# Expert phase: a spare page for one early weight piece, one piece fetched ahead, working tiles relocated, and the zero-filled first scatter removed

A Trainium2 kernel in raw Bass, reviewed for correctness before it was run.

## The reference

~~~python
import math
import jax, jax.numpy as jnp
from jax import lax
import numpy as np
D_MODEL = 1024
BATCH = 1
SEQ = 256
DEPTH = 1
MEM_LEN = 256
NORM_EPS = 1e-6
SSD_HEAD_DIM = 64
SSD_HEADS = D_MODEL // SSD_HEAD_DIM
SSD_INNER = SSD_HEADS * SSD_HEAD_DIM
SSD_GROUPS = 4
SSD_HEADS_PER_GROUP = SSD_HEADS // SSD_GROUPS
SSD_STATE = 128
SSD_CONV = 4
SSD_CHUNK = 128
SSD_CONV_CH = SSD_INNER + 2 * SSD_GROUPS * SSD_STATE
FOX_HEAD_DIM = 128
FOX_HEADS = D_MODEL // FOX_HEAD_DIM
FOX_INNER = FOX_HEADS * FOX_HEAD_DIM
Q_BLOCK = 128
N_BRANCH = 2
IN_SPLITS = (SSD_INNER, SSD_CONV_CH, SSD_HEADS, FOX_INNER, FOX_INNER, FOX_INNER, FOX_HEADS, N_BRANCH * D_MODEL)
IN_COLS = sum(IN_SPLITS)
X_HEADS = 4
X_HEAD_DIM = D_MODEL // X_HEADS
N_EXPERTS = 32
TOP_K = 4
D_EXPERT = D_MODEL
SWIGLU_ALPHA = 1.702
SWIGLU_LIMIT = 7.0
EXPERT_BLOCK = 128
kernel_name = 'hybrid_ssd_fox_moe_layer'
def rms_norm(x, g):
    xf = x.astype(jnp.float32)
    y = xf * lax.rsqrt(jnp.mean(xf * xf, axis=-1, keepdims=True) + NORM_EPS)
    return (y * g.astype(jnp.float32)).astype(x.dtype)
def causal_depthwise_conv(x, w, b):
    ch = x.shape[-1]
    y = lax.conv_general_dilated(x, w[:, None, :].astype(x.dtype), window_strides=(1,),
                                 padding=[(SSD_CONV - 1, 0)],
                                 dimension_numbers=('NWC', 'WIO', 'NWC'),
                                 feature_group_count=ch)
    return y + b
def ssd_branch(z, xbc, dt_raw, conv_w, conv_b, dt_bias, a_log, d_skip, norm_g):
    Bsz, S, _ = z.shape
    G, E, P, N, Lc = SSD_GROUPS, SSD_HEADS_PER_GROUP, SSD_HEAD_DIM, SSD_STATE, SSD_CHUNK
    nc = S // Lc
    xbc = jax.nn.silu(causal_depthwise_conv(xbc, conv_w, conv_b))
    xs, b_ssm, c_ssm = jnp.split(xbc, [SSD_INNER, SSD_INNER + G * N], axis=-1)
    dt = jax.nn.softplus(dt_raw.astype(jnp.float32) + dt_bias)
    a = -jnp.exp(a_log.astype(jnp.float32)) * dt
    X = xs.reshape(Bsz, nc, Lc, G, E, P)
    Xdt = X * dt.reshape(Bsz, nc, Lc, G, E, 1)
    Bc = b_ssm.reshape(Bsz, nc, Lc, G, N)
    Cc = c_ssm.reshape(Bsz, nc, Lc, G, N)
    a = a.reshape(Bsz, nc, Lc, G, E).transpose(0, 1, 3, 4, 2)
    a_cum = jnp.cumsum(a, axis=-1)
    diff = a_cum[..., :, None] - a_cum[..., None, :]
    causal = jnp.tril(jnp.ones((Lc, Lc), dtype=bool))
    decay_mat = jnp.exp(jnp.where(causal, diff, -jnp.inf))
    cb = jnp.einsum('bclgn,bcsgn->bcgls', Cc, Bc)
    y_diag = jnp.einsum('bcgels,bcsgep->bclgep', cb[:, :, :, None] * decay_mat, Xdt)
    decay_states = jnp.exp(a_cum[..., -1:] - a_cum)
    chunk_states = jnp.einsum('bclgn,bcgel,bclgep->bcgepn', Bc, decay_states, Xdt)
    chunk_decay = jnp.exp(a_cum[..., -1])
    def step(state, inp):
        dec, new = inp
        return dec[..., None, None] * state + new, state
    init = jnp.zeros((Bsz, G, E, P, N), jnp.float32)
    _, states_in = lax.scan(step, init, (chunk_decay.transpose(1, 0, 2, 3),
                                         chunk_states.transpose(1, 0, 2, 3, 4, 5).astype(jnp.float32)))
    states_in = states_in.transpose(1, 0, 2, 3, 4, 5)
    y_off = jnp.einsum('bclgn,bcgepn,bcgel->bclgep', Cc, states_in, jnp.exp(a_cum))
    y = y_diag + y_off + d_skip.reshape(G, E, 1) * X
    y = y.reshape(Bsz, S, G, E * P)
    gated = y * jax.nn.silu(z).reshape(Bsz, S, G, E * P)
    out = rms_norm(gated, norm_g.reshape(G, E * P))
    return out.reshape(Bsz, S, SSD_INNER).astype(z.dtype)
def fox_attention(q, k, v, log_f):
    Bsz, S, H, dh = q.shape
    nb = S // Q_BLOCK
    scale = dh ** -0.5
    c = jnp.cumsum(log_f, axis=1)
    c_keys = c.transpose(0, 2, 1)
    qb = q.reshape(Bsz, nb, Q_BLOCK, H, dh).transpose(1, 0, 2, 3, 4)
    cqb = c.reshape(Bsz, nb, Q_BLOCK, H).transpose(1, 0, 2, 3)
    kpos = jnp.arange(S)
    def block(args):
        qi, ci, i = args
        s = jnp.einsum('bqhd,bkhd->bhqk', qi, k).astype(jnp.float32) * scale
        s = s + ci.transpose(0, 2, 1)[..., None] - c_keys[:, :, None, :]
        qpos = i * Q_BLOCK + jnp.arange(Q_BLOCK)
        s = jnp.where(kpos[None, :] <= qpos[:, None], s, -jnp.inf)
        p = jax.nn.softmax(s, axis=-1)
        return jnp.einsum('bhqk,bkhd->bqhd', p.astype(v.dtype), v)
    out = lax.map(block, (qb, cqb, jnp.arange(nb)))
    return out.transpose(1, 0, 2, 3, 4).reshape(Bsz, S, H * dh)
def memory_cross_attention(u, mem_n, w_q, w_kv, w_o):
    Bsz, S, D = u.shape
    M = mem_n.shape[1]
    q = (u @ w_q).reshape(Bsz, S, X_HEADS, X_HEAD_DIM)
    kv = (mem_n @ w_kv).reshape(Bsz, M, 2, X_HEADS, X_HEAD_DIM)
    k, v = kv[:, :, 0], kv[:, :, 1]
    s = jnp.einsum('bshd,bmhd->bhsm', q, k).astype(jnp.float32) * (X_HEAD_DIM ** -0.5)
    p = jax.nn.softmax(s, axis=-1)
    o = jnp.einsum('bhsm,bmhd->bshd', p.astype(v.dtype), v).reshape(Bsz, S, X_HEADS * X_HEAD_DIM)
    return o @ w_o
def moe_ffn(u, w_router, b_router, w1, b1, w2, b2):
    Bsz, S, D = u.shape
    xf = u.reshape(-1, D)
    n_tok = xf.shape[0]
    logits = (xf @ w_router + b_router).astype(jnp.float32)
    top_vals, top_idx = lax.top_k(logits, TOP_K)
    gates = jax.nn.softmax(top_vals, axis=-1)
    nk = n_tok * TOP_K
    flat_e = top_idx.reshape(-1)
    flat_tok = jnp.arange(nk, dtype=jnp.int32) // TOP_K
    flat_w = gates.reshape(-1)
    order = jnp.argsort(flat_e)
    se = flat_e[order]
    counts = jnp.zeros((N_EXPERTS,), jnp.int32).at[flat_e].add(1)
    padded = (counts + EXPERT_BLOCK - 1) // EXPERT_BLOCK * EXPERT_BLOCK
    start = jnp.cumsum(counts) - counts
    pend = jnp.cumsum(padded)
    pstart = pend - padded
    dest = pstart[se] + (jnp.arange(nk, dtype=jnp.int32) - start[se])
    n_blocks = (nk + EXPERT_BLOCK - 1) // EXPERT_BLOCK + N_EXPERTS
    n_rows = n_blocks * EXPERT_BLOCK
    row_tok = jnp.full((n_rows,), n_tok, jnp.int32).at[dest].set(flat_tok[order])
    row_w = jnp.zeros((n_rows,), jnp.float32).at[dest].set(flat_w[order])
    blk_e = jnp.minimum(jnp.searchsorted(pend, jnp.arange(n_blocks, dtype=jnp.int32) * EXPERT_BLOCK,
                                         side='right'), N_EXPERTS - 1)
    x_pad = jnp.concatenate([xf, jnp.zeros((1, D), xf.dtype)], axis=0)
    x_rows = x_pad[row_tok].reshape(n_blocks, EXPERT_BLOCK, D)
    def expert_block(args):
        xb, e = args
        hgl = xb @ w1[e] + b1[e]
        glu = jnp.minimum(hgl[:, :D_EXPERT], SWIGLU_LIMIT)
        lin = jnp.clip(hgl[:, D_EXPERT:], -SWIGLU_LIMIT, SWIGLU_LIMIT)
        act = glu * jax.nn.sigmoid(SWIGLU_ALPHA * glu) * (lin + 1.0)
        return act @ w2[e] + b2[e]
    y_rows = lax.map(expert_block, (x_rows, blk_e)).reshape(n_rows, D)
    y_rows = y_rows * row_w[:, None].astype(y_rows.dtype)
    out = jax.ops.segment_sum(y_rows, row_tok, num_segments=n_tok + 1)[:n_tok]
    return out.reshape(Bsz, S, D).astype(u.dtype)
def hybrid_layer(h, mem, norm_mix_g, w_in, conv_w, conv_b, dt_bias, a_log, d_skip, ssd_norm_g,
                 w_ssd_branch, b_forget, w_fox_branch, b_gates, w_out, norm_cross_g, norm_mem_g,
                 w_cross_q, w_cross_kv, w_cross_o, norm_ffn_g, w_router, b_router,
                 w_expert_in, b_expert_in, w_expert_out, b_expert_out):
    Bsz, S, D = h.shape
    u = rms_norm(h, norm_mix_g)
    proj = u @ w_in
    cuts = np.cumsum(IN_SPLITS)[:-1].tolist()
    z, xbc, dt_raw, q, k, v, f_logit, gate_logit = jnp.split(proj, cuts, axis=-1)
    y_ssd = ssd_branch(z, xbc, dt_raw, conv_w, conv_b, dt_bias, a_log, d_skip, ssd_norm_g)
    log_f = jax.nn.log_sigmoid((f_logit + b_forget).astype(jnp.float32))
    hs = (Bsz, S, FOX_HEADS, FOX_HEAD_DIM)
    y_fox = fox_attention(q.reshape(hs), k.reshape(hs), v.reshape(hs), log_f)
    gates = jax.nn.sigmoid(gate_logit + b_gates.reshape(-1)).reshape(Bsz, S, N_BRANCH, D)
    merged = gates[:, :, 0] * (y_ssd @ w_ssd_branch) + gates[:, :, 1] * (y_fox @ w_fox_branch)
    h = h + merged @ w_out
    h = h + memory_cross_attention(rms_norm(h, norm_cross_g), rms_norm(mem, norm_mem_g),
                                   w_cross_q, w_cross_kv, w_cross_o)
    h = h + moe_ffn(rms_norm(h, norm_ffn_g), w_router, b_router,
                    w_expert_in, b_expert_in, w_expert_out, b_expert_out)
    return h
def setup_inputs(seed: int = 0) -> dict:
    key = jax.random.key(seed)
    ks = jax.random.split(key, 32)
    f32 = jnp.float32
    L = DEPTH
    def normal(k, shape, scale):
        return jax.random.normal(k, shape, f32) * scale
    def gain(k, shape):
        return 1.0 + 0.05 * jax.random.normal(k, shape, f32)
    dt0 = jnp.exp(jax.random.uniform(ks[6], (L, SSD_HEADS), f32, math.log(1e-3), math.log(1e-1)))
    return {
        'x': normal(ks[0], (BATCH, SEQ, D_MODEL), 1.0),
        'mem': normal(ks[1], (BATCH, MEM_LEN, D_MODEL), 1.0),
        'norm_mix_g': gain(ks[2], (L, D_MODEL)),
        'w_in': normal(ks[3], (L, D_MODEL, IN_COLS), D_MODEL ** -0.5),
        'conv_w': normal(ks[4], (L, SSD_CONV, SSD_CONV_CH), SSD_CONV ** -0.5),
        'conv_b': normal(ks[5], (L, SSD_CONV_CH), 0.02),
        'dt_bias': dt0 + jnp.log(-jnp.expm1(-dt0)),
        'a_log': jnp.log(jax.random.uniform(ks[7], (L, SSD_HEADS), f32, 1.0, 16.0)),
        'd_skip': gain(ks[8], (L, SSD_HEADS)),
        'ssd_norm_g': gain(ks[9], (L, SSD_INNER)),
        'w_ssd_branch': normal(ks[10], (L, SSD_INNER, D_MODEL), SSD_INNER ** -0.5),
        'b_forget': 2.0 + 0.5 * jax.random.normal(ks[11], (L, FOX_HEADS), f32),
        'w_fox_branch': normal(ks[12], (L, FOX_INNER, D_MODEL), FOX_INNER ** -0.5),
        'b_gates': normal(ks[13], (L, N_BRANCH, D_MODEL), 0.02),
        'w_out': normal(ks[14], (L, D_MODEL, D_MODEL), D_MODEL ** -0.5),
        'norm_cross_g': gain(ks[15], (L, D_MODEL)),
        'norm_mem_g': gain(ks[16], (L, D_MODEL)),
        'w_cross_q': normal(ks[17], (L, D_MODEL, X_HEADS * X_HEAD_DIM), D_MODEL ** -0.5),
        'w_cross_kv': normal(ks[18], (L, D_MODEL, 2 * X_HEADS * X_HEAD_DIM), D_MODEL ** -0.5),
        'w_cross_o': normal(ks[19], (L, X_HEADS * X_HEAD_DIM, D_MODEL), D_MODEL ** -0.5),
        'norm_ffn_g': gain(ks[20], (L, D_MODEL)),
        'w_router': normal(ks[21], (L, D_MODEL, N_EXPERTS), D_MODEL ** -0.5),
        'b_router': normal(ks[22], (L, N_EXPERTS), 0.01),
        'w_expert_in': normal(ks[23], (L, N_EXPERTS, D_MODEL, 2 * D_EXPERT), D_MODEL ** -0.5),
        'b_expert_in': normal(ks[24], (L, N_EXPERTS, 2 * D_EXPERT), 0.02),
        'w_expert_out': normal(ks[25], (L, N_EXPERTS, D_EXPERT, D_MODEL), D_EXPERT ** -0.5),
        'b_expert_out': normal(ks[26], (L, N_EXPERTS, D_MODEL), 0.02),
        'norm_final_g': gain(ks[27], (D_MODEL,)),
    }
def reference(x, mem, norm_mix_g, w_in, conv_w, conv_b, dt_bias, a_log, d_skip, ssd_norm_g,
              w_ssd_branch, b_forget, w_fox_branch, b_gates, w_out, norm_cross_g, norm_mem_g,
              w_cross_q, w_cross_kv, w_cross_o, norm_ffn_g, w_router, b_router,
              w_expert_in, b_expert_in, w_expert_out, b_expert_out, norm_final_g):
    h = x
    for l in range(DEPTH):
        h = hybrid_layer(h, mem, norm_mix_g[l], w_in[l], conv_w[l], conv_b[l], dt_bias[l], a_log[l],
                         d_skip[l], ssd_norm_g[l], w_ssd_branch[l], b_forget[l], w_fox_branch[l],
                         b_gates[l], w_out[l], norm_cross_g[l], norm_mem_g[l], w_cross_q[l],
                         w_cross_kv[l], w_cross_o[l], norm_ffn_g[l], w_router[l], b_router[l],
                         w_expert_in[l], b_expert_in[l], w_expert_out[l], b_expert_out[l])
    return rms_norm(h, norm_final_g)
_drawn_inputs = setup_inputs
def setup_inputs(seed=0):
    import zlib
    import numpy as np
    out = dict(_drawn_inputs(seed))
    spreads = {}
    factors = {'norm_cross_g': 3.188, 'b_expert_in': 5.777, 'b_expert_out': 6.636, 'b_gates': 3.649}
    for name, (base, spread) in spreads.items():
        noise = np.random.default_rng([zlib.crc32(name.encode()), seed]).standard_normal(out[name].shape)
        drawn = base * np.exp(spread * noise) if base else spread * noise
        out[name] = __import__('jax').numpy.asarray(drawn.astype(out[name].dtype))
    for name, factor in factors.items():
        out[name] = (out[name] * factor).astype(out[name].dtype)
    return out
~~~

## The kernel before

This version passed the check below.

Parts that the change does not touch are left out, as marked.

~~~python
from contextlib import ExitStack
import numpy as np
import concourse.bass as bass
from concourse import mybir
D = 1024
S = 256
P = 128
KT = D // P
TB = S // P
SSD_H, SSD_P = 16, 64
SSD_G = 4
FOX_H = 8
X_H, X_D = 4, 256
NE, TOPK = 32, 4
DE = 1024
SLOTS = 64
MAX_EXTRA = S // SLOTS - 1
MAX_ITEMS = NE + TOPK * S // SLOTS
NI = 64
CHUNKS = 3
BY_HALF = 21
LAST_TWO = CHUNKS * (NE - 2)
PIECES = CHUNKS * NE - 2
EPS = 1e-6
LIMIT, ALPHA = 7.0, 1.702
NO_SLOT = 4096.0
MASKED = -1e30
NO_LOGIT = -3e38
TABLES_AT = 2
FOX_SCALE = 128 ** -0.5
X_SCALE = X_D ** -0.5
C_Z, C_XBC, C_DT, C_Q, C_K, C_V, C_F, C_G = 0, 1024, 3072, 3088, 4112, 5136, 6160, 6168
def layer_program(nc, x, mem, norm_mix_g, w_in, conv_w, conv_b, dt_bias, a_log, d_skip, ssd_norm_g,
                  w_ssd, b_forget, w_fox, b_gates, w_out, norm_cross_g, norm_mem_g, w_cq, w_ckv, w_co,
                  norm_ffn_g, w_router, b_router, w_ein, b_ein, w_eout, b_eout, norm_final_g, out):
    f32, f32r, i32, u32 = mybir.dt.float32, mybir.dt.float32r, mybir.dt.int32, mybir.dt.uint32
    ALU = mybir.AluOpType
    ACT = mybir.ActivationFunctionType
    AX = mybir.AxisListType
    sums = nc.dram_tensor("sums", (SSD_H + FOX_H, S), f32, kind="Internal").ap()
    units = []
    def add(name, w, col0, *numbers):
# ... lines 43 to 59 left out
    NU = len(units)
    ON_ACT = {"xbc", "z", "q", "gate", "cq"}
    BY_TOKEN = {"v", "cv"}
# ... lines 63 to 67 left out
    SPLIT = {"u": 0, "yssd": 4, "mu": 8, "merged": 12, "u2": 16}
    SSD_FILL = {}
    for h_, n_ in zip((0, 1, 3, 4, 5, 7, 8, 9, 11, 12, 13, 15), range(12)):
        SSD_FILL[h_] = (("q", "k", "v")[n_ // 4], n_ % 4)
    FOX_FILL = {h_: ("gate", h_ + 1) for h_ in range(1, 7)} | {7: ("ssd", 0), 8: ("ssd", 1)}
    PJ = 3
    with ExitStack() as ctx:
        def sb(name, shape, dt=f32):
            return ctx.enter_context(nc.sbuf_tensor(name, shape, dt))
        def sem(name):
            return ctx.enter_context(nc.semaphore(name))
        PAGE = 2048
        arena = sb("arena", [P, 25 * PAGE])
        arena_at = nc.sbuf_base - 4 * 25 * PAGE
        def page(n, count=PAGE, at=0):
            return arena[:, n * PAGE + at:n * PAGE + at + count]
        def tiles(ap, n):
            return ap.rearrange("p (c t) -> p c t", c=n)
        def rounded(name, first, shape):
            return nc.alloc_sbuf_tensor_at(name, shape, f32r, offset=arena_at + 4 * PAGE * first)
        xin = tiles(page(0), TB)
        memin = tiles(page(1), TB)
        xb = tiles(page(2, 16 * 260), 16)
        cbm = tiles(page(4, 1536, 64), SSD_G)
        PT = page(4, 384, 64)
        xc = tiles(page(5, 2 * PAGE), 16)
        zs = tiles(page(8), KT)
        xdt = tiles(page(9), TB)
        qT, kT, V = tiles(page(0), KT), tiles(page(1), KT), tiles(page(7), TB)
        dm = [page(2, 384, 384 * j) for j in range(4)]
        ytmp = [page(3, 256, 256 * j) for j in range(2)]
        gate = tiles(page(2, 2 * PAGE), 16)
        merged = tiles(page(5), KT)
        mtmp = tiles(page(0), KT)
# ... lines 102 to 105 left out
        xPT = [page(21, 512, 1024 + 512 * j) for j in range(2)]
        w_raw = nc.alloc_sbuf_tensor_at("w_raw", [P, 2, KT, 256], f32, offset=arena_at + 4 * PAGE * 14)
        raw_w = [w_raw[:, j, :, :] for j in range(2)]
        w_hi = rounded("w_hi", 12, [P, 4, KT, P])
        w_lo = rounded("w_lo", 10, [P, 4, KT, P])
        splits = {}
        for name, first in (("A", 16), ("B", 18), ("C", 8)):
            splits[name] = [rounded(f"{name}_{part}", first + j, [P, KT, S]) for j, part in enumerate(("hi", "lo"))]
        A_, B_, C_ = splits["A"], splits["B"], splits["C"]
        muT = tiles(page(20), KT)
        sq = tiles(page(21), KT)
        hT = tiles(page(22), KT)
        xtok = tiles(page(22), TB)
        uT = tiles(page(23), KT)
        def w_at(at, n):
            return page(12, n, at)
        xgs, xgT, glu, sig, lin, actT, ys = (w_at(512 * j, 512) for j in range(7))
        sgT, sg = w_at(3584, 256), w_at(3840, 256)
        outsb = tiles(page(1), TB)
        late = page(24)
        fmask = late[:, 0:384]
        c_g = late[:, 384:512]
        late_at = arena_at + 4 * 24 * PAGE
        acT = late[0:24, 512:512 + S]
        head_sums = tiles(page(18, 2 * PAGE), SSD_H)
        fox_sums = tiles(page(23), FOX_H)
        wdf = late[:, 768:1024].rearrange("p (k n) -> p k n", k=KT)
        prow = late[:, 1024:1152]
        prow2 = late[0:16, 1152:1280]
        raw, sp, af = (tiles(late[:, at:at + 48], TB) for at in (1280, 1328, 1376))
        dt = tiles(late[:, 1424:1456], TB)
        alog, dall = late[:, 1456:1472], late[:, 1472:1488]
        dsk, bdf = late[:, 1488:1496], late[:, 1496:1520]
        W_AT = (0, 2, 4, 6, 8, 10, 14, 16, 18, 20, 23)
# ... lines 140 to 197 left out
        ps = ctx.enter_context(nc.psum_tensor("ps", [P, 8, 512], f32))
        CW, CB, G_MIX, G_CROSS, G_MEM, G_FFN, G_SSD, B_GATE = 0, 64, 80, 88, 96, 104, 112, 120
# ... lines 200 to 238 left out
            sem("lg_psum"), sem("top_ready"), sem("ex_ready"), sem("msk_ready"))
        cnt_psum, extra_ready, off_psum, posm_ready, ptr_psum, ptr_ready = (
            sem("cnt_psum"), sem("extra_ready"), sem("off_psum"), sem("posm_ready"),
            sem("ptr_psum"), sem("ptr_ready"))
        table_ready, item_psum, item_ready, meta_ready = (
            sem("table_ready"), sem("item_psum"), sem("item_ready"), sem("meta_ready"))
        ld_b1, ld_b2 = sem("ld_b1"), sem("ld_b2")
        b1_rounded, b1_ready = sem("b1_rounded"), sem("b1_ready")
        ld_g = sem("ld_g")
        e_loaded = [sem(f"e_loaded{b}") for b in range(len(W_AT))]
        last_loaded = [[sem(f"last_loaded{b}_{k}") for k in range(4)] for b in range(2)]
        e_used, first_page = sem("e_used"), sem("first_page")
        sel_ready, sg_ready, selb_ready = sem("sel_ready"), sem("sg_ready"), sem("selb_ready")
        h_psum, glu_ready, sig_ready, act_ready = (sem("h_psum"), sem("glu_ready"),
                                                   sem("sig_ready"), sem("act_ready"))
        xg_psum, xg_copied, xgt_psum, xgt_ready = (sem("xg_psum"), sem("xg_copied"),
                                                   sem("xgt_psum"), sem("xgt_ready"))
        sgt_psum, sgt_ready, at_psum, at_ready = (sem("sgt_psum"), sem("sgt_ready"),
                                                  sem("at_psum"), sem("at_ready"))
        y_psum, y_ready = sem("y_psum"), sem("y_ready")
        f_inverse, f_ahead = sem("f_inverse"), sem("f_ahead")
        acc_done, f_sq, f_root, out_ready, stored = (sem("acc_done"), sem("f_sq"), sem("f_root"),
                                                     sem("out_ready"), sem("stored"))
        def e_at(n):
            last = CHUNKS * (NE - 2)
            if n < last:
                return n // CHUNKS, n % CHUNKS
            return ((NE - 2, 0), (NE - 2, 1), (NE - 1, 0), (NE - 1, 1), (NE - 2, 2), (NE - 1, 2))[n - last]
        def e_source(n, h):
            i, s = e_at(n)
            if s < 2:
                return w_ein[0, i, 512 * s:512 * (s + 1), :].rearrange("(p h c) n -> p h (c n)", h=2, c=2)[:, h, :]
            return w_eout[0, i].rearrange("(p h c) n -> p h (c n)", h=2, c=4)[:, h, :]
        def e_slot(n, h):
            m = 2 * n + h
            return m % 11 if m < 22 else 2 * ((n + 4) % 5) + h
        def e_half(n, h):
            return page(W_AT[e_slot(n, h)], 2 * PAGE)
        def e_free(n, h):
            i, s = e_at(n)
            if s == 0:
                return e_used, 4 * i + h + 1
            if h:
                return (h_psum, y_psum)[s - 1], i + 1
            return e_used, 4 * i + 2 + s
        def by_half(n):
            return n < BY_HALF or n >= LAST_TWO
        filled, loads = [0] * 11, {}
        for n_ in range(CHUNKS * NE):
            for h_ in range(2):
                b_ = e_slot(n_, h_) - (0 if by_half(n_) else h_)
                if n_ < PIECES and (h_ == 0 or by_half(n_)):
                    filled[b_] += 32 if 2 * n_ + h_ <= 12 else 16
                loads[n_, h_] = (e_loaded[b_], filled[b_])
        def whole(engine, expert, s, quad):
            to = page(W_AT[2 * quad], 4 * PAGE)
            if s < 2:
                source = w_ein[0, expert, 512 * s:512 * (s + 1), :].rearrange("(p c) n -> p (c n)", c=4)
            else:
                source = w_eout[0, expert].rearrange("(p c) n -> p (c n)", c=8)
            engine.dma_start(to, source).then_inc(e_loaded[2 * quad], 16)
        block = ctx.enter_context(nc.Block())
        @block.sync
        def _(sp_):
            for half in range(2):
                cols = slice(512 * half, 512 * (half + 1))
                sp_.dma_start(xin[:, :, cols], x[0][:, cols].rearrange("(b p) d -> p b d", p=P)).then_inc(ld_xs[half], 16)
            def load(u):
                if u >= 2:
                    sp_.wait_ge(w_lo_ready, 2 * (u - 1))
                sp_.dma_start(raw_w[u % 2], units[u][2].rearrange("(k p) n -> p k n", p=P)).then_inc(w_loaded[u % 2], 16)
            def piece(m, k):
                n, h, cols = m // 2, m % 2, slice(PAGE * k, PAGE * (k + 1))
                sp_.dma_start(e_half(n, h)[:, cols], e_source(n, h)[:, cols]).then_inc(e_loaded[e_slot(n, h)], 16)
            load(0)
            load(1)
# ... lines 315 to 332 left out
            for u in range(unit("out", 3), unit("cv", 1)):
                load(u)
                if ahead:
                    if ahead[0] == (10, 0):
                        sp_.wait_ge(a_lo_ready, SPLIT["u2"] + 4)
                    piece(*ahead.pop(0))
            load(unit("cv", 1))
            sp_.wait_ge(w_done, 2 * unit("cq", 3) + 2)
            piece(4, 0)
            load(unit("cv", 2))
            piece(4, 1)
            for u in range(unit("cv", 3), unit("co", 2)):
                load(u)
            sp_.wait_ge(x_psum, X_H)
            piece(9, 0)
            piece(3, 0)
            sp_.wait_ge(w_done, 2 * unit("cv", 3) + 2)
            piece(8, 0)
            load(unit("co", 2))
            piece(8, 1)
            load(unit("co", 3))
            sp_.wait_ge(xo_psum, X_H)
            piece(3, 1)
            sp_.wait_ge(w_lo_ready, 2 * (NU - 1))
            piece(6, 0)
            sp_.wait_ge(w_lo_ready, 2 * NU)
            piece(6, 1)
            sp_.wait_ge(w_done, 2 * (NU - 1))
            piece(5, 0)
            sp_.wait_ge(w_done, 2 * NU)
            piece(5, 1)
            for k in range(2):
                piece(7, k)
            sp_.wait_ge(ms_psum, 2)
            piece(9, 1)
            sp_.dma_start(gfin, norm_final_g.partition_broadcast(P)).then_inc(ld_g, 16)
            owner = {e_slot(m // 2, m % 2): m for m in range(11)}
            for n in range(CHUNKS, CHUNKS * NE):
                for h in range(2):
                    m = 2 * n + h
                    if m < 11:
                        continue
                    b = e_slot(n, h)
                    was, owner[b] = owner[b], m
                    if m in (11, 12):
                        sp_.wait_ge(first_page, m - 10)
                        piece(m, 0)
                        sp_.wait_ge(*e_free(0, m - 11))
                        piece(m, 1)
                        continue
                    if by_half(n) or h:
                        sp_.wait_ge(*e_free(was // 2, was % 2))
                    if n >= PIECES:
                        for k in range(2):
                            cols = slice(PAGE * k, PAGE * (k + 1))
                            sp_.dma_start(e_half(n, h)[:, cols], e_source(n, h)[:, cols]).then_inc(last_loaded[n - PIECES][2 * h + k], 16)
                    elif by_half(n):
                        sp_.dma_start(e_half(n, h), e_source(n, h)).then_inc(e_loaded[b], 16)
                    elif h:
                        whole(sp_, *e_at(n), b // 2)
                if n == 5 * CHUNKS:
                    sp_.wait_ge(item_psum, 1)
                    sp_.dma_start(b2[0:NE, :], b_eout[0]).then_inc(ld_b2, 16)
            sp_.wait_ge(meta_ready, 1)
            sp_.wait_ge(item_ready, 1)
            n_items = sp_.value_load(meta[0:1, NI:NI + 1], min_val=NE, max_val=MAX_ITEMS)
            with sp_.If(n_items > NE):
                with sp_.Fori(NE, n_items) as i:
                    e = sp_.value_load(meta[0:1, bass.ds(i, 1)], min_val=0, max_val=NE - 1)
                    sp_.wait_ge(y_psum, i)
                    for s in range(CHUNKS):
                        whole(sp_, e, s, s)
            for tb in range(TB):
                for half in range(2):
                    cols = slice(512 * half, 512 * (half + 1))
                    sp_.wait_ge(out_ready, 4 if tb else half + 1)
                    sp_.dma_start(out[0, tb * P:(tb + 1) * P, cols], outsb[:, tb, cols]).then_inc(stored, 16)
            sp_.wait_ge(stored, 16 * 2 * TB)
        @block.gpsimd
        def _(pool):
            done = [0]
            def link(ins):
                done[0] += 1
                ins.then_inc(pool_chain, 1)
                pool.wait_ge(pool_chain, done[0])
            nc.gpsimd.memset(ident[:, :], 0.0).then_inc(pool_chain, 1)
            nc.gpsimd.memset(tri[:, :], 1.0).then_inc(pool_chain, 1)
            nc.gpsimd.memset(fmask[:, :], 0.0).then_inc(pool_chain, 1)
            done[0] = 3
            pool.wait_ge(pool_chain, 3)
            nc.gpsimd.affine_select(out=ident[:, :], in_=ident[:, :], compare_op=ALU.not_equal, fill=1.0,
                                    base=0, pattern=[[-1, P]], channel_multiplier=1).then_inc(consts, 1)
            nc.gpsimd.memset(c_d[:, :], 1.0 / D).then_inc(consts, 1)
            nc.gpsimd.memset(eps[:, :], EPS).then_inc(consts, 1)
            for at in (0, 256):
                nc.gpsimd.affine_select(out=tri[:, at:at + P], in_=tri[:, at:at + P], compare_op=ALU.is_ge,
                                        fill=0.0, base=0, pattern=[[1, P]], channel_multiplier=-1).then_inc(consts, 1)
# ... lines 430 to 438 left out
            nc.gpsimd.memset(wdf[:, :, 24:32], 0.0).then_inc(stack_ready, 1)
            pool.wait_ge(consts, 12)
            for g in range(4):
                rows = slice(32 * g, 32 * (g + 1))
                pool.wait_ge(stack_ready, g + 1)
                nc.gpsimd.tensor_copy(stack[rows, :], ident[rows, rows]).then_inc(stack_ready, 1)
            pool.wait_ge(stack_ready, 5)
            link(nc.gpsimd.memset(halves[:, :], 0.0))
            for h in range(2):
# ... lines 448 to 454 left out
            done[0] += 3 + MAX_EXTRA
            pool.wait_ge(pool_chain, done[0])
            pool.wait_ge(ld_small, 16 * 8)
            for j in range(2):
                rows = slice(64 * j, 64 * (j + 1))
                nc.gpsimd.tensor_copy(dsk[rows, :], dall[rows, j:SSD_H:2]).then_inc(dsk_ready, 1)
                pool.wait_ge(dsk_ready, j + 1)
            pool.wait_ge(prm_ready, 1)
            nc.gpsimd.tensor_tensor(wrt[:, :, :], wrt[:, :, :],
                                    prm[:, G_FFN:G_FFN + KT].unsqueeze(2).to_broadcast([P, KT, NE]),
                                    ALU.mult).then_inc(wrt_ready, 1)
            pool.wait_ge(cb_ready, SSD_G)
            def group_squares(g):
                pool.wait_ge(gsq, 2 * g + 2)
                nc.gpsimd.tensor_tensor(sq[:, 2 * g, :], sq[:, 2 * g, :], sq[:, 2 * g + 1, :], ALU.add).then_inc(gsq_summed, 1)
            for h in range(SSD_H):
                if h in (7, 11, 15):
                    group_squares((h - 7) // 4)
                pool.wait_ge(s_exp, h + 1)
                nc.gpsimd.tensor_tensor(dm[h % 4], dm[h % 4], cbm[:, h // 4, :], ALU.mult).then_inc(s_mt, 1)
            group_squares(3)
            for n in range(2):
                for pair in (1, 2):
                    pool.wait_ge(squared, 4 * n + pair + 1)
                    link(nc.gpsimd.tensor_tensor(sq[:, 0:2, :], sq[:, 0:2, :], sq[:, 2 * pair:2 * pair + 2, :], ALU.add))
                nc.gpsimd.tensor_tensor(sq[:, 0, :], sq[:, 0, :], sq[:, 1, :], ALU.add).then_inc(sq_summed, 1)
            pool.wait_ge(w_done, 2 * NU)
            nc.gpsimd.memset(ys, 0.0).then_inc(y_ready, 1)
            nc.gpsimd.memset(sgT, 0.0).then_inc(sgt_ready, 1)
        @block.tensor
        def _(pe):
            mm = nc.tensor.matmul
            idn = ident[:, :]
            def transposes(src, n):
                for j in range(4):
                    if n:
                        pe.wait_ge(tr_copied, 4 * (n - 1) + j + 1)
                    elif j % 2 == 0:
                        pe.wait_ge(ld_xs[j // 2], 16)
                    for c in (2 * j, 2 * j + 1):
                        for tb in range(TB):
                            at = (c % 2) * S + tb * P
                            last = nc.tensor.transpose(ps[:, 4 + j, at:at + P], src[:, tb, c * P:(c + 1) * P], idn)
                    last.then_inc(tr_psum, 1)
            def mean_squares(squares, count, summed=0):
                for c in range(KT):
                    if summed and 1 <= c <= 5:
                        continue
                    if summed and c == 0:
                        pe.wait_ge(sq_summed, summed)
                    elif c % 2 == 0:
                        pe.wait_ge(squares, count + c // 2 + 1)
                    for tb in range(TB):
                        last = mm(ps[:, 3, 508 + tb:509 + tb], sq[:, c, tb * P:(tb + 1) * P], c_d[:, 0:1],
                                  start=(c == 0 and tb == 0), stop=(c == KT - 1), skip_group_check=True)
                last.then_inc(ms_psum, 1)
            def inverse_rows(n):
# ... lines 512 to 516 left out
            def project(name, n, act, ready=None, between=None, within=None):
                u = unit(name, n)
                a_hi, a_lo = act
                if u >= PJ:
                    on_act, count = drained(u - PJ)
                    pe.wait_ge(act_drained if on_act else dve_drained, count)
                def tile_ready(k):
                    if ready and k % ready[2] == 0:
                        pe.wait_ge(ready[0], ready[1] + k // ready[2] + 1)
                for j in range(2):
# ... lines 527 to 535 left out
                    else:
# ... lines 537 to 546 left out
                        if j == 0:
                            last.then_inc(w_done, 1)
                            if between:
                                between()
                last.then_inc(w_done, 2 if name in BY_TOKEN else 1)
            pe.wait_ge(consts, 2)
            transposes(xin, 0)
# ... lines 554 to 829 left out
            def gathered_transposes(i1):
                first = type(i1) is int and i1 == 1
                pe.wait_ge(xg_copied, i1 + (0 if first else 1))
                for m in range(4):
                    if first and m == 2:
                        last.then_inc(xgt_psum, 1)
                        pe.wait_ge(xg_copied, 2)
                    bank, at = (3, 2 * P + m * P) if first and m < 2 else (2, m * P)
                    last = nc.tensor.transpose(ps[:, bank, at:at + P], xgs[:, m:512:4], idn)
                last.then_inc(xgt_psum, 1)
            def scatter(each=None):
                for tb in range(TB):
                    for half in range(2):
                        rows = slice(64 * half, 64 * (half + 1))
                        last = mm(ps[:, 4 + 2 * tb + half, :], sgT[rows, tb * P:(tb + 1) * P], ys[rows, :],
                                  start=False, stop=bool(each), skip_group_check=True)
                    if each:
# ... lines 847 to 857 left out
            gathered_transposes(1)
            def weights_in(i, parts):
                first = type(i) is int and i == 0
                pe.wait_ge(xgt_ready, i + (1 if first else 2))
                for s in range(2):
                    for h in range(2):
                        if first and (s, h) == (0, 1):
                            pe.wait_ge(xgt_ready, 2)
                        w, loaded = parts[2 * s + h]
                        if loaded:
                            pe.wait_ge(*loaded)
                        for c in range(2):
                            for b in range(2):
                                for half in range(2):
                                    columns = w[:, 2048 * c + b * DE:2048 * c + (b + 1) * DE].rearrange("p (q a m) -> p q a m", a=2, m=4)
                                    last = mm(ps[64 * half:64 * (half + 1), b, :], xg_cols[:, 2 * h + c, s, :],
                                              columns[:, :, half, :], start=False, stop=(s + h + c == 3), skip_group_check=True)
                            if type(i) is int and (i, s, c) == (0, 0, 0):
                                last.then_inc(first_page, 1)
                        last.then_inc(h_psum if s + h == 2 else e_used, 1)
                        if type(i) is int and i == TABLES_AT:
                            if (s, h) == (0, 1):
                                pe.wait_ge(y_ready, i + 1)
                                further_rows()
                            elif (s, h) == (1, 0):
                                further_items()
            def scattered(i):
                pe.wait_ge(y_ready, i + 1)
                pe.wait_ge(sgt_ready, i + 1)
                scatter()
            def gates(i):
                pe.wait_ge(sg_ready, 2 * i + 2)
                if type(i) is int and i == TABLES_AT:
                    pe.wait_ge(item_ready, 1)
                for tb in range(TB):
                    last = nc.tensor.transpose(ps[:, 3, tb * P:(tb + 1) * P], sg[:, tb * P:(tb + 1) * P], idn)
                last.then_inc(sgt_psum, 1)
            def acts(i):
                pe.wait_ge(act_ready, i + 1)
                for m in range(4):
                    last = nc.tensor.transpose(ps[:, 0, m * P:(m + 1) * P], lin[:, m:512:4], idn)
                last.then_inc(at_psum, 1)
            def next_bias(i):
# ... lines 901 to 913 left out
            def out_pass(cols, bank, w, h, c):
                for half in range(2):
                    at = D * c + 512 * half
                    last = mm(ps[64 * half:64 * (half + 1), bank, :], cols[:, c, h, :], w[:, at:at + 512],
                              start=(h + c == 0), stop=(h + c == 4))
                return last
            def item(i, parts):
                weights_in(i, parts)
                scattered(i)
                gather(i + 2)
                gates(i)
                acts(i)
                gathered_transposes(i + 2)
                next_bias(i)
                pe.wait_ge(sgt_ready, i + 2)
                weights_out(i, parts)
            def last_two(i):
                def out_piece(b, cols, bank, k):
                    pe.wait_ge(last_loaded[b][k], 16)
                    for c in (2 * (k % 2), 2 * (k % 2) + 1):
                        last = out_pass(cols, bank, e_half(PIECES + b, k // 2), k // 2, c)
                    return last
                weights_in(i, parts_of(i))
                scattered(i)
                gather(i + 2)
                gates(i)
                acts(i)
                gathered_transposes(i + 2)
                next_bias(i)
                weights_in(i + 1, parts_of(i + 1))
                pe.wait_ge(sgt_ready, i + 2)
                pe.wait_ge(at_ready, i + 1)
                for k in range(2):
                    out_piece(0, at_cols, 3, k)
                acts(i + 1)
                out_piece(0, at_cols, 3, 2)
                out_piece(0, at_cols, 3, 3).then_inc(y_psum, 1)
                pe.wait_ge(at_ready, i + 2)
                out_piece(1, xg_cols, 2, 0)
                scattered(i + 1)
                gates(i + 1)
                for k in range(1, 4):
                    last = out_piece(1, xg_cols, 2, k)
                last.then_inc(y_psum, 1)
                pe.wait_ge(sgt_ready, i + 3)
            place = {e_at(n): n for n in range(CHUNKS * NE)}
            def parts_of(i):
                out = []
                for s in range(CHUNKS):
                    n = place[i, s]
                    for h in range(2):
                        own = n < PIECES and (h == 0 or by_half(n))
                        out.append((e_half(n, h), loads[n, h] if own else None))
                return out
            def expert(i):
                item(i, parts_of(i))
            def five_parts(group, first, i):
                out = []
                for h_, (w, loaded) in enumerate(parts_of(i)):
                    if loaded:
                        loaded = loaded[0], 48 * group + (loaded[1] - 48 * first)
# ... lines 975 to 980 left out
            pe.wait_ge(meta_ready, 1)
            n_items = pe.value_load(meta[0:1, NI:NI + 1], min_val=NE, max_val=MAX_ITEMS)
            pe.wait_ge(ld_b2, 16)
            for j in range(4):
                mm(ps[:, 4 + j, :], gtT[:, (j // 2) * P:(j // 2 + 1) * P], b2[0:NE, (j % 2) * 512:(j % 2 + 1) * 512],
                   start=False, stop=False, skip_group_check=True)
            with pe.Fori(first, first + 4) as group:
                for k in range(5):
                    item(5 * group + (looped - 5 * first + k), five_parts(group, first, looped + k))
            for i in range(looped + 20, NE - 2):
                expert(i)
            last_two(NE - 2)
            with pe.If(n_items > NE):
                pe.wait_ge(y_ready, NE + 1)
                gather(NE + 1)
                gathered_transposes(NE + 1)
                next_bias(NE - 1)
                with pe.Fori(NE, n_items) as i:
                    item(i, [(page(W_AT[2 * s + h], 2 * PAGE), None if h else (e_loaded[2 * s], 16 * i + (filled[2 * s] - 16 * (NE - 1))))
                             for s in range(CHUNKS) for h in range(2)])
            pe.wait_ge(y_ready, n_items + 1)
            scatter(acc_done)
        @block.scalar
        def _(act):
            A = nc.scalar.activation
            done = [0]
            def link(ins):
                done[0] += 1
                ins.then_inc(act_chain, 1)
                act.wait_ge(act_chain, done[0])
            def squares(n, src, blocks=range(TB)):
                for tb in blocks:
                    A(page(21, D, D * tb), src[:, tb, :], ACT.Square, accum_out=smal[:, tb, 2:3]).then_inc(tr_squared, 1)
            def root(n):
# ... lines 1015 to 1018 left out
                if n < 2:
                    A(st[:, :], smal[:, :, 2], ACT.Sqrt, scale=1.0 / D, bias=eps[:, :]).then_inc(ms_root, 1)
                else:
                    A(st[:, :], ps[:, 3, 508:508 + TB], ACT.Sqrt, bias=eps[:, :]).then_inc(ms_root, 1)
            def split_weights(u):
                if u == NU:
                    return
                for j in range(2):
                    split_tile(u, j)
            def split_tile(u, j):
                p = 2 * u + j
                act.wait_ge(w_loaded[u % 2], 16 * (u // 2 + 1))
                if p >= 4:
                    act.wait_ge(w_done, p - 3)
                A(w_hi[:, p % 4, :, :], raw_w[u % 2][:, :, j * P:(j + 1) * P], ACT.Copy).then_inc(w_hi_ready, 1)
            def split_act(name, src, dst, ready, count, step):
# ... lines 1035 to 1046 left out
            def drain(name, n):
                u = unit(name, n)
                if name not in ON_ACT:
                    return
                act.wait_ge(w_done, 2 * u + 2)
                bank = ps[:, u % PJ, :]
                two = bank.rearrange("p (a b) -> p a b", a=2)
# ... lines 1054 to 1067 left out
            for at, src in ((CW, conv_w[0].rearrange("k (c p) -> (k c) p", p=P)),
# ... lines 1069 to 1073 left out
                            (G_SSD, ssd_norm_g[0].rearrange("(c p) -> c p", p=P))):
                act.dma_start(prow[at:at + src.shape[0], :], src).then_inc(ld_prm, 16)
            act.dma_start(prow2[:, :], b_gates[0].rearrange("b (c p) -> (b c) p", p=P)).then_inc(ld_prm, 16)
            act.dma_start(prow3[:, :], norm_ffn_g[0].rearrange("(r p) -> r p", p=512)).then_inc(ld_prm, 16)
# ... lines 1078 to 1170 left out
            for n in range(4):
                step("fox", n)
                if n == 0:
                    act.wait_ge(w_done, 2 * unit("ssd", 3) + 2)
                    split_act("mu", muT, B_, normed, 2, 0)
                act.wait_ge(merge_made, n + 1)
# ... lines 1177 to 1243 left out
            def gathered_copy(i1):
                act.wait_ge(xg_psum, i1)
                A(xgs, ps[:, 2, :], ACT.Copy).then_inc(xg_copied, 1)
            act.wait_ge(xg_psum, 1)
            for q in range(2):
                A(gathered_half(xgs, q), gathered_half(ps[:, 2, :], q), ACT.Copy).then_inc(xg_copied, 1)
            act.wait_ge(meta_ready, 1)
            n_items = act.value_load(meta[0:1, NI:NI + 1], min_val=NE, max_val=MAX_ITEMS)
            def sigmoid(i):
                act.wait_ge(glu_ready, i + 1)
                A(sig, glu, ACT.Sigmoid, scale=ALPHA).then_inc(sig_ready, 1)
            def gates(i):
                act.wait_ge(sgt_psum, i + 1)
                A(sgT, ps[:, 3, 0:S], ACT.Copy).then_inc(sgt_ready, 1)
            def acts(i, to=actT):
                act.wait_ge(at_psum, i + 1)
                A(to, ps[:, 0, :], ACT.Copy).then_inc(at_ready, 1)
            def result(i, bank=3):
                act.wait_ge(y_psum, i + 1)
                A(ys, ps[:, bank, :], ACT.Copy).then_inc(y_ready, 1)
            def item(i):
                sigmoid(i)
# ... lines 1266 to 1304 left out
            act.wait_ge(f_inverse, 2)
            A(outsb[:, 1, 0:512], xgs, ACT.Copy, scale=smal[:, 1, 1:2]).then_inc(out_ready, 1)
        @block.vector
        def _(dve):
            V_ = nc.vector
# ... lines 1310 to 1360 left out
            def drain(name, n):
                u = unit(name, n)
                if name in ON_ACT:
                    return
                dve.wait_ge(w_done, 2 * u + 2)
                bank = ps[:, u % PJ, :]
                two = bank.rearrange("p (a b) -> p a b", a=2)
# ... lines 1368 to 1395 left out
            def conv(n):
                pair = (2 * n, 2 * n + 1)
                for tap in range(1, 4):
                    for c in pair:
                        if tap == 1:
                            dve.wait_ge(conv_begun, c + 1)
                        else:
                            dve.wait_ge(dve_chain, done[0] - 1 if tap == 2 or c == pair[0] else done[0])
                        ins = V_.scalar_tensor_tensor(out=xc[:, c, :], in0=xb[:, c, 1 + tap:1 + tap + S],
                                                      scalar=prm[:, CW + 16 * tap + c:CW + 16 * tap + c + 1],
# ... lines 1406 to 1666 left out
            def item(i):
# ... lines 1668 to 1673 left out
                dve.wait_ge(h_psum, i + 1)
                V_.tensor_scalar(glu, ps[:, 0, :], LIMIT, None, ALU.min).then_inc(glu_ready, 1)
                V_.tensor_scalar(lin, ps[:, 1, :], LIMIT, -LIMIT, ALU.min, ALU.max).then_inc(dve_chain, 1)
                dve.wait_ge(dve_chain, 2 * i + (done[0] + 1))
                V_.scalar_tensor_tensor(out=lin, in0=lin, scalar=1.0, in1=glu, op0=ALU.add, op1=ALU.mult).then_inc(dve_chain, 1)
                dve.wait_ge(dve_chain, 2 * i + (done[0] + 2))
                dve.wait_ge(sig_ready, i + 1)
                V_.tensor_tensor(lin, lin, sig, ALU.mult).then_inc(act_ready, 1)
                bias_row(i + 1)
            for i in range(TABLES_AT + 1):
# ... lines 1684 to 1696 left out
            dve.wait_ge(acc_done, 2)
            V_.tensor_tensor(xgs, ps[:, 6, :], gfin[:, 0:512], ALU.mult).then_inc(f_ahead, 1)
            for tb in range(TB):
                dve.wait_ge(f_root, tb + 1)
# ... lines 1701 to 1706 left out
INPUTS = ["x", "mem", "norm_mix_g", "w_in", "conv_w", "conv_b", "dt_bias", "a_log", "d_skip", "ssd_norm_g",
# ... lines 1708 to 1710 left out
def kernel(**inputs):
# ... lines 1712 to 1715 left out
    for name in INPUTS:
        a = np.ascontiguousarray(inputs[name])
        arrays[f"in_{name}"] = a
        args.append(nc.dram_tensor(f"in_{name}", a.shape, mybir.dt.from_np(a.dtype), kind="ExternalInput").ap())
    args.append(nc.dram_tensor("out_h", (1, S, D), mybir.dt.float32, kind="ExternalOutput").ap())
# ... lines 1721 to 1724 left out
~~~

## The change

The change gives the weight stream one more page before the expert loop starts. The second half of piece 3 goes to `spare` (page 12), and the page it used to fill takes the second half of piece 14 early, so the DMA queues stay busy during the cross-attention tail. The per-item working tiles are repacked from page 13 on to release page 12. The zeroed `ys`/`sgT` start-up is dropped, so the first item skips its scatter and the `y_ready` and `sgt_ready` waits shift down by one.

~~~diff
--- before.py
+++ after.py
@@ -26,8 +26,9 @@
 NO_SLOT = 4096.0
 MASKED = -1e30
 NO_LOGIT = -3e38
 TABLES_AT = 2
+SPARED, AHEAD = 3, 14
 FOX_SCALE = 128 ** -0.5
 X_SCALE = X_D ** -0.5
 C_Z, C_XBC, C_DT, C_Q, C_K, C_V, C_F, C_G = 0, 1024, 3072, 3088, 4112, 5136, 6160, 6168
 def layer_program(nc, x, mem, norm_mix_g, w_in, conv_w, conv_b, dt_bias, a_log, d_skip, ssd_norm_g,
@@ -117,11 +118,13 @@
         hT = tiles(page(22), KT)
         xtok = tiles(page(22), TB)
         uT = tiles(page(23), KT)
         def w_at(at, n):
-            return page(12, n, at)
-        xgs, xgT, glu, sig, lin, actT, ys = (w_at(512 * j, 512) for j in range(7))
-        sgT, sg = w_at(3584, 256), w_at(3840, 256)
+            return page(13, n, at)
+        xgs, xgT, glu = (w_at(512 * j, 512) for j in range(3))
+        sgT, sg = w_at(1536, 256), w_at(1792, 256)
+        sig, lin, actT, ys = (w_at(2048 + 512 * j, 512) for j in range(4))
+        spare = page(12)
         outsb = tiles(page(1), TB)
         late = page(24)
         fmask = late[:, 0:384]
         c_g = late[:, 384:512]
@@ -247,8 +250,9 @@
         ld_g = sem("ld_g")
         e_loaded = [sem(f"e_loaded{b}") for b in range(len(W_AT))]
         last_loaded = [[sem(f"last_loaded{b}_{k}") for k in range(4)] for b in range(2)]
         e_used, first_page = sem("e_used"), sem("first_page")
+        spare_loaded, ahead_loaded = sem("spare_loaded"), sem("ahead_loaded")
         sel_ready, sg_ready, selb_ready = sem("sel_ready"), sem("sg_ready"), sem("selb_ready")
         h_psum, glu_ready, sig_ready, act_ready = (sem("h_psum"), sem("glu_ready"),
                                                    sem("sig_ready"), sem("act_ready"))
         xg_psum, xg_copied, xgt_psum, xgt_ready = (sem("xg_psum"), sem("xg_copied"),
@@ -287,9 +291,9 @@
         for n_ in range(CHUNKS * NE):
             for h_ in range(2):
                 b_ = e_slot(n_, h_) - (0 if by_half(n_) else h_)
                 if n_ < PIECES and (h_ == 0 or by_half(n_)):
-                    filled[b_] += 32 if 2 * n_ + h_ <= 12 else 16
+                    filled[b_] += 32 if 2 * n_ + h_ <= 12 and 2 * n_ + h_ != SPARED else 16
                 loads[n_, h_] = (e_loaded[b_], filled[b_])
         def whole(engine, expert, s, quad):
             to = page(W_AT[2 * quad], 4 * PAGE)
             if s < 2:
@@ -351,15 +355,17 @@
             load(unit("co", 2))
             piece(8, 1)
             load(unit("co", 3))
             sp_.wait_ge(xo_psum, X_H)
-            piece(3, 1)
+            ahead_of = AHEAD // 2, AHEAD % 2
+            sp_.dma_start(e_half(*ahead_of)[:, PAGE:2 * PAGE], e_source(*ahead_of)[:, PAGE:2 * PAGE]).then_inc(ahead_loaded, 16)
             sp_.wait_ge(w_lo_ready, 2 * (NU - 1))
             piece(6, 0)
             sp_.wait_ge(w_lo_ready, 2 * NU)
             piece(6, 1)
             sp_.wait_ge(w_done, 2 * (NU - 1))
             piece(5, 0)
+            sp_.dma_start(spare, e_source(SPARED // 2, SPARED % 2)[:, PAGE:2 * PAGE]).then_inc(spare_loaded, 16)
             sp_.wait_ge(w_done, 2 * NU)
             piece(5, 1)
             for k in range(2):
                 piece(7, k)
@@ -381,8 +387,11 @@
                         piece(m, 1)
                         continue
                     if by_half(n) or h:
                         sp_.wait_ge(*e_free(was // 2, was % 2))
+                    if m == AHEAD:
+                        piece(m, 0)
+                        continue
                     if n >= PIECES:
                         for k in range(2):
                             cols = slice(PAGE * k, PAGE * (k + 1))
                             sp_.dma_start(e_half(n, h)[:, cols], e_source(n, h)[:, cols]).then_inc(last_loaded[n - PIECES][2 * h + k], 16)
@@ -477,11 +486,8 @@
                 for pair in (1, 2):
                     pool.wait_ge(squared, 4 * n + pair + 1)
                     link(nc.gpsimd.tensor_tensor(sq[:, 0:2, :], sq[:, 0:2, :], sq[:, 2 * pair:2 * pair + 2, :], ALU.add))
                 nc.gpsimd.tensor_tensor(sq[:, 0, :], sq[:, 0, :], sq[:, 1, :], ALU.add).then_inc(sq_summed, 1)
-            pool.wait_ge(w_done, 2 * NU)
-            nc.gpsimd.memset(ys, 0.0).then_inc(y_ready, 1)
-            nc.gpsimd.memset(sgT, 0.0).then_inc(sgt_ready, 1)
         @block.tensor
         def _(pe):
             mm = nc.tensor.matmul
             idn = ident[:, :]
@@ -866,25 +872,33 @@
                         w, loaded = parts[2 * s + h]
                         if loaded:
                             pe.wait_ge(*loaded)
                         for c in range(2):
+                            w_c = w[:, PAGE * c:PAGE * (c + 1)]
+                            if c and type(i) is int and (i, s, h) == (0, 1, 1):
+                                w_c = spare
+                                pe.wait_ge(spare_loaded, 16)
+                            elif c and type(i) is int and (i, s, h) == (2, 1, 0):
+                                pe.wait_ge(ahead_loaded, 16)
                             for b in range(2):
                                 for half in range(2):
-                                    columns = w[:, 2048 * c + b * DE:2048 * c + (b + 1) * DE].rearrange("p (q a m) -> p q a m", a=2, m=4)
+                                    columns = w_c[:, b * DE:(b + 1) * DE].rearrange("p (q a m) -> p q a m", a=2, m=4)
                                     last = mm(ps[64 * half:64 * (half + 1), b, :], xg_cols[:, 2 * h + c, s, :],
                                               columns[:, :, half, :], start=False, stop=(s + h + c == 3), skip_group_check=True)
                             if type(i) is int and (i, s, c) == (0, 0, 0):
                                 last.then_inc(first_page, 1)
                         last.then_inc(h_psum if s + h == 2 else e_used, 1)
                         if type(i) is int and i == TABLES_AT:
                             if (s, h) == (0, 1):
-                                pe.wait_ge(y_ready, i + 1)
+                                pe.wait_ge(y_ready, i)
                                 further_rows()
                             elif (s, h) == (1, 0):
                                 further_items()
             def scattered(i):
-                pe.wait_ge(y_ready, i + 1)
-                pe.wait_ge(sgt_ready, i + 1)
+                if type(i) is int and i == 0:
+                    return
+                pe.wait_ge(y_ready, i)
+                pe.wait_ge(sgt_ready, i)
                 scatter()
             def gates(i):
                 pe.wait_ge(sg_ready, 2 * i + 2)
                 if type(i) is int and i == TABLES_AT:
@@ -924,9 +938,9 @@
                 gates(i)
                 acts(i)
                 gathered_transposes(i + 2)
                 next_bias(i)
-                pe.wait_ge(sgt_ready, i + 2)
+                pe.wait_ge(sgt_ready, i + 1)
                 weights_out(i, parts)
             def last_two(i):
                 def out_piece(b, cols, bank, k):
                     pe.wait_ge(last_loaded[b][k], 16)
@@ -940,9 +954,9 @@
                 acts(i)
                 gathered_transposes(i + 2)
                 next_bias(i)
                 weights_in(i + 1, parts_of(i + 1))
-                pe.wait_ge(sgt_ready, i + 2)
+                pe.wait_ge(sgt_ready, i + 1)
                 pe.wait_ge(at_ready, i + 1)
                 for k in range(2):
                     out_piece(0, at_cols, 3, k)
                 acts(i + 1)
@@ -954,9 +968,9 @@
                 gates(i + 1)
                 for k in range(1, 4):
                     last = out_piece(1, xg_cols, 2, k)
                 last.then_inc(y_psum, 1)
-                pe.wait_ge(sgt_ready, i + 3)
+                pe.wait_ge(sgt_ready, i + 2)
             place = {e_at(n): n for n in range(CHUNKS * NE)}
             def parts_of(i):
                 out = []
                 for s in range(CHUNKS):
@@ -990,16 +1004,16 @@
             for i in range(looped + 20, NE - 2):
                 expert(i)
             last_two(NE - 2)
             with pe.If(n_items > NE):
-                pe.wait_ge(y_ready, NE + 1)
+                pe.wait_ge(y_ready, NE)
                 gather(NE + 1)
                 gathered_transposes(NE + 1)
                 next_bias(NE - 1)
                 with pe.Fori(NE, n_items) as i:
                     item(i, [(page(W_AT[2 * s + h], 2 * PAGE), None if h else (e_loaded[2 * s], 16 * i + (filled[2 * s] - 16 * (NE - 1))))
                              for s in range(CHUNKS) for h in range(2)])
-            pe.wait_ge(y_ready, n_items + 1)
+            pe.wait_ge(y_ready, n_items)
             scatter(acc_done)
         @block.scalar
         def _(act):
             A = nc.scalar.activation
~~~

## The check

The check is the build for the chip, then a run in the instruction-level simulator with its race detector on. The run must end, and the outputs must be finite and agree with the reference within bounds. The ways it can end:

A. it passes
B. a data race: two accesses to the same memory (SBUF, PSUM or DRAM) that nothing orders, a PSUM bank conflict among them
C. a semaphore race: a wait that different increments can meet, or an increment or clear that is not ordered with a wait and can change what the wait sees
D. deadlock or hang: instructions wait on each other for ever, whether the build finds the cycle, the simulator stops, or the run times out
E. NaN or inf turns up in an output or on the way
F. wrong values: finite, but they differ from the reference by more than the check allows
G. a read of memory that was never written or still holds another tile's data, or an access out of bounds
H. the build refuses the kernel: no space, an operand or instruction that the hardware rules do not allow, or a check of the builder such as low-precision accumulation
I. the chip stops the program with an error

## The review, before the run

**Working-tile placement (least trusted).** `page(n, count, at)` is `arena[:, n * PAGE + at : ...]` with `PAGE = 2048`. Before, the nine tiles filled 4096 columns from page 12, so they occupied pages 12 and 13. Those are exactly the pages that `W_AT = (0, 2, 4, 6, 8, 10, 14, ...)` skips.

Now `w_at` starts at page 13. `xgs`, `xgT`, `glu`, `sgT` and `sg` fill columns 0..2047, which is all of page 13. `sig, lin, actT, ys = (w_at(2048 + 512 * j, 512) ...)` starts at 13·2048 + 2048 = 14·2048, so these four tiles cover all of page 14. `W_AT` is unchanged and `W_AT[6]` is 14, so weight slot 6 owns pages 14 and 15.

Slot 6 is live at that moment. `piece(6, 0)` has m = 6, n = 3, h = 0, which is expert 1's first input half, and it writes page 14 after `w_lo_ready >= 2 * (NU - 1)`. PE waits for `e_loaded[6]` only in `weights_in(1)`.

In item 0, ACT writes `sig` after `glu_ready >= 1`, and DVE writes `lin` after `h_psum >= 1`. That chain needs pieces 0..3 and `spare_loaded`, never `e_loaded[6]`. The DMA write and these engine writes touch the same bytes with no wait on `e_loaded[6]` between them. The Trainium skill's page "DMA: Bandwidth & Descriptors" says completion is not FIFO per issuing engine, so I do not rely on the later `spare` load on the same queue to close this.

A second pair exists even if that DMA landed early. `result(0)` writes `ys` (page 14, columns 1536..2047) after `y_psum >= 1`. PE goes straight on to `weights_in(1)`, which waits for `xgt_ready` and the weight load and then reads all of page 14. The wait `y_ready >= 1` comes only afterwards, in `scattered(1)`. Any run that got past the race would also multiply activations in as expert 1's weights.

**Spare page.** Page 12 holds `w_hi` buffers 0 and 1. `w_done >= 2 * (NU - 1)` leaves only the last unit, which uses buffers 2 and 3 if NU is even, the same parity on which `piece(5, 0)` already relies. PE waits `spare_loaded >= 16` before reading it at (0, 1, 1), c = 1. Safe.

**Piece 14 ahead.** Its slot is 14 % 11 = 3, pages 6 and 7. The early half goes to page 7 after the same `xo_psum` wait that `piece(3, 1)` had. `e_at(7)` is (2, 1), matching the wait on `ahead_loaded` at (2, 1, 0), c = 1. The later `piece(m, 0)` touches page 6 only, after `e_free(1, 1)`, which is `h_psum >= 1`. Safe.

**Load counts.** `filled[3]` gains 16 for piece 3, whose only counted DMA is `piece(3, 0)`, then 16 for piece 14. The PE wait values agree.

**Shifted counters.** `result(i)` leaves `y_ready` at i + 1, so `scattered(i)` needs i. ACT `gates(i)` leaves `sgt_ready` at i + 1, matching the wait before `weights_out(i)`. In `last_two`, i + 1 = NE - 1 and i + 2 = NE fit. The extra-item wait of NE and the final `n_items` fit as well. `scattered(0)` returns early, and the scatter it skips added only zeros. Waits in the omitted lines could still hold an old count, but none is visible.

**Page 13.** Its last `w_hi` readers are PE matmuls that precede the gather on the same engine, so `xgs` and its neighbours are ordered.

**Layout and numerics.** `w_c[:, b * DE:(b + 1) * DE]` selects the same columns as before. `ys` and `sgT` are written in full before their first read.

A 0.03, B 0.87, C 0.01, D 0.03, E 0.01, F 0.03, G 0.01, H 0.01, I 0.00

Forecast: B.

## The result

The version failed with a data race.

~~~text
RaceCondition: Single-core race (core 0)
WRITE(arena) without proper synchronization with prior op READ(arena) which is PE instruction #3249, but this WRITE is only synchronized with PE instructions through #3246.
Prior Instruction I-4257 :  PE Matmult out=[dt.float32@ps_set+512:[[4096, 64], [1, 512]]] in=[dt.float32@arena_set+29696:[[51200, 128], [8, 128], [1, 4]], dt.float32@arena_set+27136:[[51200, 128], [1, 64]]] start_tensor_calc=False stop_tensor_calc=False tile_size=(128, 64) tile_position=(0, 0) 
Current Instruction I-6573 : ACT Activation wait:S[y_psum]>=1 out=[dt.float32@arena_set+30208:[[51200, 128], [1, 512]]] in=[dt.float32@ps_set+1536:[[4096, 128], [1, 512]], 0, 1, 0] func=ActivationFunctionType.Copy  update:S[y_ready]++1
~~~

## The repair

A later version passed the same check. Against the failing version:

~~~diff
--- before.py
+++ after.py
@@ -113,19 +113,19 @@
         for name, first in (("A", 16), ("B", 18), ("C", 8)):
             splits[name] = [rounded(f"{name}_{part}", first + j, [P, KT, S]) for j, part in enumerate(("hi", "lo"))]
         A_, B_, C_ = splits["A"], splits["B"], splits["C"]
         muT = tiles(page(20), KT)
         sq = tiles(page(21), KT)
         hT = tiles(page(22), KT)
         xtok = tiles(page(22), TB)
         uT = tiles(page(23), KT)
         def w_at(at, n):
-            return page(13, n, at)
+            return page(13, n, at) if at < PAGE else page(12, n, at - PAGE)
         xgs, xgT, glu = (w_at(512 * j, 512) for j in range(3))
         sgT, sg = w_at(1536, 256), w_at(1792, 256)
         sig, lin, actT, ys = (w_at(2048 + 512 * j, 512) for j in range(4))
         spare = page(12)
         outsb = tiles(page(1), TB)
         late = page(24)
         fmask = late[:, 0:384]
         c_g = late[:, 384:512]
         late_at = arena_at + 4 * 24 * PAGE
~~~

## Why

**The fault.** The cause is the new placement `return page(13, n, at)` together with `sig, lin, actT, ys = (w_at(2048 + 512 * j, 512) for j in range(4))`. `page` slices the arena linearly, so `at = 2048` from page 13 begins at 13·2048 + 2048 = 28672, which is page 14. The old base of page 12 made the nine tiles fill pages 12 and 13, which `W_AT = (0, 2, 4, 6, 8, 10, 14, ...)` skips. `W_AT[6]` is 14, so weight slot 6 now shares page 14 with four working tiles.

**The message.**
- The write goes to `arena_set+30208` = 28672 + 1536, 512 columns wide. That is `ys`. The instruction waits for `y_psum>=1`, so it is ACT's `result(0)`.
- The read starts at `arena_set+29696` = 28672 + 1024, with 128 groups of 4 at step 8, so it runs to column 30715. It writes 64 partitions of `ps_set+512`, which is bank 1. Its other operand starts at 27136 = 13·2048 + 512, the start of `xgT`.
- This is a `weights_in` matmul with b = 1 and half = 0 on the first page of slot 6. Slot 6 first holds m = 6, so n = 3, h = 0: `e_at(3)` is (1, 0), the first input half of expert 1. The trip is `weights_in(1)`.

**Order of events.** `y_psum` reaches 1 with the last matmul of `weights_out(0)`. That releases ACT to write `ys`. PE goes on to `weights_in(1)`, whose waits are on `xgt_ready` and the weight load. PE does not wait for `y_ready >= 1` until `scattered(1)`, after those reads. Nothing makes ACT wait for them either.

The numbers fit. If #3246 carries the `y_psum` increment, #3247 and #3248 are b = 0, half 0 and 1. They read columns 0..1023 and miss `ys` at 1536..2047. #3249, b = 1 and half 0, is the first to overlap. The body of `weights_out` is not printed, so the identity of #3246 is an inference, as is the assumption that waits take no number of their own.

A semaphore between these two would not have been enough. In item 0, `sig`, `lin` and `actT` are written over columns 0..1535 of the same page before expert 1 reads it as weights.

**The repair.** The single changed line returns `page(12, n, at - PAGE)` for offsets of 2048 and above. The tiles `sig`, `lin`, `actT` and `ys` now fill page 12, and none of the nine tiles touches a weight slot. The five tiles below 2048 stay on page 13. All other lines of the change stand as they were, the shifted counts, the piece fetched ahead and the removed memsets included.

It is a cure, because it removes the overlap rather than ordering it. Page 12 is also `spare`, and that reuse is ordered. PE waits `spare_loaded` and reads `spare` only at (0, 1, 1), c = 1. The last matmul there carries `h_psum`. `lin` is written after `h_psum >= 1`, `sig` after `glu_ready >= 1` which follows it, and `actT` and `ys` later still. The start-up `memset(ys, 0.0)` is gone, so nothing writes those tiles while `spare` is loading.

**Not settled.** The message names one pair. It does not show whether the load by `piece(6, 0)` was also unordered with the item 0 writes of `sig`, `lin` and `actT`, nor what values the run would have given.

## On a chip

Yes: the engines share those bytes, so once the load by `piece(6, 0)` has landed, item 0's `sig`, `lin` and `actT` writes replace expert 1's input weights on page 14, and a `ys` write that lands before the reads end could replace more of them. The output would then be wrong whichever way the `ys` pair falls. This rests on the code's addresses and on the Trainium skill's "Trainium Architecture — The Big Picture", which says engines run independently and that unsynchronised access to the same memory is a real hazard. No chip run is shown.

## The review in hindsight

The forecast was right. The deciding step was the arithmetic "13·2048 + 2048 = 14·2048" set against `W_AT[6]` being 14, done for the tiles' end as well as their start.

The pair the tool reported is the one the review put second: `ys` written by `result(0)` after `y_psum >= 1`, against the page 14 reads in `weights_in(1)`, with the `y_ready` wait only in `scattered(1)`. The review led with the load by `piece(6, 0)` against `sig` and `lin`. Those writes come before `result(0)` in item 0, since `y_psum` depends on `act_ready` and that on `sig_ready`. Yet the message names `ys`. So the run does not confirm that the load is unordered with them. The checker may order loads of one queue, or left-out lines may do it.

By the code's addresses, a run past the race in which that load landed before item 0's writes would use activations as weights, as the review said; no run shows it. The review's phrase "exactly the pages" overlooks page 22, which `W_AT` also skips; nothing here turned on it.

## What to carry to other kernels

When working tiles are moved inside a hand-laid arena, compute the first and last column of every tile and compare the whole range between them with the table of pages owned by others; a linear offset does not skip owned pages. If two tenants share a page in turn, find the last read and the last write of the first on each engine, its DMAs included, and check that every writer of the second, loads included, is ordered behind the completion of all of them. When an engine writes a result tile after a producer's semaphore, also check what that producer reads next, because it may run ahead into the same bytes.
